# A change to a kernel

A Trainium2 kernel in Tile for eight cores. Each change is traced through the code before it is run; then its result is given, and at the end why.

## The inputs

From the reference program:

~~~python
D_MODEL = 1024
BATCH = 1
SEQ = 512
DEPTH = 1
DEC_BATCH = 1
DEC_SEQ = 1024
PAST_LEN = 128
GRID_W = 64
HEAD_DIM = 64
A_HEADS = 8
A_KV_HEADS = 2
A_GROUP = A_HEADS // A_KV_HEADS
B_HEADS = 8
NA_ROWS_MAX = 8
NA_COLS = 16
Q_BLOCK = 128
D_FF = 4 * D_MODEL
ROPE_THETA = 10000.0
ALPHA = (2 * DEPTH) ** 0.25
BETA = (8 * DEPTH) ** -0.25
EPS = 1e-6
A_Q = A_HEADS * HEAD_DIM
A_KV = A_KV_HEADS * HEAD_DIM
B_W = B_HEADS * HEAD_DIM
N_IN = A_Q + 2 * A_KV + 3 * B_W + 2 * D_MODEL
SPLIT_POINTS = [A_Q, A_Q + A_KV, A_Q + 2 * A_KV, A_Q + 2 * A_KV + B_W,
                A_Q + 2 * A_KV + 2 * B_W, A_Q + 2 * A_KV + 3 * B_W,
                A_Q + 2 * A_KV + 3 * B_W + D_MODEL]
RPB_R = 2 * NA_ROWS_MAX - 1
RPB_C = 2 * NA_COLS - 1
kernel_name = "hybrid_gqa_natten_deepnorm_encoder"
_drawn_inputs = setup_float32
def setup_float32(seed: int = 0) -> dict:
    key = jax.random.key(0)
    ks = jax.random.split(key, 20)
    f32 = jnp.float32
    nrm = lambda k, shape, s: jax.random.normal(k, shape, f32) * s
    return {
        "x_prompt": nrm(ks[0], (BATCH, SEQ, D_MODEL), 1.0),
        "x_sample": nrm(ks[1], (DEC_BATCH, DEC_SEQ, D_MODEL), 1.0),
        "c_prompt": nrm(ks[2], (BATCH, D_MODEL), 1.0),
        "c_sample": nrm(ks[3], (DEC_BATCH, D_MODEL), 1.0),
        "w_ada": nrm(ks[4], (DEPTH, D_MODEL, 6 * D_MODEL), 0.5 * D_MODEL ** -0.5),
        "b_ada": nrm(ks[5], (DEPTH, 6 * D_MODEL), 0.02),
        "w_in": nrm(ks[6], (DEPTH, D_MODEL, N_IN), D_MODEL ** -0.5),
        "q_norm_a": 1.0 + nrm(ks[7], (DEPTH, HEAD_DIM), 0.05),
        "k_norm_a": 1.0 + nrm(ks[8], (DEPTH, HEAD_DIM), 0.05),
        "rpb_b": nrm(ks[9], (DEPTH, B_HEADS, RPB_R, RPB_C), 0.1),
        "w_out_a": nrm(ks[10], (DEPTH, A_Q, D_MODEL), A_Q ** -0.5),
        "w_out_b": nrm(ks[11], (DEPTH, B_W, D_MODEL), B_W ** -0.5),
        "w_out": nrm(ks[12], (DEPTH, D_MODEL, D_MODEL), BETA * D_MODEL ** -0.5),
        "ln_mix_g": 1.0 + nrm(ks[13], (DEPTH, D_MODEL), 0.05),
        "ln_mix_b": nrm(ks[14], (DEPTH, D_MODEL), 0.02),
        "w_ff1": nrm(ks[15], (DEPTH, D_MODEL, D_FF), D_MODEL ** -0.5),
        "w_ff2": nrm(ks[16], (DEPTH, D_FF, D_MODEL), BETA * D_FF ** -0.5),
        "ln_ff_g": 1.0 + nrm(ks[17], (DEPTH, D_MODEL), 0.05),
        "ln_ff_b": nrm(ks[18], (DEPTH, D_MODEL), 0.02),
    }
def setup_float32(seed=0):
    import zlib
    import numpy as np
    out = dict(_drawn_inputs(seed))
    spreads = {}
    factors = {'q_norm_a': 8.0, 'k_norm_a': 8.0, 'rpb_b': 8.0, 'ln_mix_b': 2.807, 'ln_ff_b': 2.909}
    for name, (base, spread) in spreads.items():
        noise = np.random.default_rng([zlib.crc32(name.encode()), seed]).standard_normal(out[name].shape)
        drawn = base * np.exp(spread * noise) if base else spread * noise
        out[name] = __import__('jax').numpy.asarray(drawn.astype(out[name].dtype))
    for name, factor in factors.items():
        out[name] = (out[name] * factor).astype(out[name].dtype)
    return out
def setup_inputs():
    return {k: jnp.asarray(v).astype(jnp.bfloat16) for k, v in setup_float32(0).items()}
~~~

## The kernel

This version passes the check below. Parts that the changes do not touch are left out, as marked.

~~~python
import numpy as np
import ml_dtypes
from concourse import mybir
import concourse.bass as bass
A = mybir.AluOpType
AF = mybir.ActivationFunctionType
AX = mybir.AxisListType.X
BF = mybir.dt.bfloat16
FH = mybir.dt.float16
F32 = mybir.dt.float32
W8 = ("core_a", "core_b", "hbm")
EPS = 1e-6
ALPHA = 2.0 ** 0.25
NEG = -1e30
def input_shard_spec():
    return {
        "x_sample": (None, W8, None),
        "x_prompt": (None, W8, None),
        "w_ada": (None, W8, None),
        "c_prompt": (None, W8),
        "c_sample": (None, W8),
        "rpb_b": (None, W8, None, None),
    }
# ... lines 24 to 41 left out
def _rope():
    out = np.zeros((8, 128, 2, 192), np.float16)
    inv = 1.0 / (10000.0 ** (np.arange(16) * 2.0 / 32))
    for r in range(8):
        t = np.concatenate([np.arange(128) + 128 * r, np.arange(64) + 64 * r])
        ang = np.concatenate([(t // 64)[:, None] * inv[None], (t % 64)[:, None] * inv[None]], -1)
        for d in range(64):
            co, si = np.cos(ang[:, d // 2]), np.sin(ang[:, d // 2])
            for h in (0, 64):
                out[r, d + h, 0] = co
                out[r, d + h, 1] = si if d % 2 == 0 else -si
    return out
def kernel(tc, ins, outs):
    nc = tc.nc
    G = [list(range(8))]
# ... lines 57 to 59 left out
    V, S, P, T = nc.vector, nc.scalar, nc.gpsimd, nc.tensor
    with tc.sbuf_pool(name="sb", bufs=1) as sb, tc.psum_pool(name="pp", bufs=1) as pp, \
            tc.manual_schedule(engines={mybir.EngineType.SP}):
        def st(shape, dt, name, tag=None, bufs=1):
            return sb.tile(shape, dt, name=name, tag=tag or name, bufs=bufs)
        cnt = [0]
        PB = {"S": 3, "ST": 2, "mm": 1, "O": 2}
        def ps(tag):
            cnt[0] += 1
            return pp.tile([128, 512], F32, name=f"ps{cnt[0]}", tag=tag, bufs=PB[tag])
        def mm(out, l, r, start=True, stop=True):
            return T.matmul(out, l, r, start=start, stop=stop, skip_group_check=True)
        rr = [0]
        def evac(out, in_, scale=None, eng=None):
            rr[0] += 1
            e = eng or ("act" if rr[0] % 2 else "dve")
            if e == "act":
                S.activation(out, in_, AF.Copy, scale=1.0 if scale is None else scale)
            elif scale is None:
                V.tensor_copy(out, in_)
            else:
                V.tensor_scalar(out=out, in0=in_, scalar1=float(scale), scalar2=None, op0=A.mult)
        eps = st([128, 1], F32, "eps")
        V.memset(eps[:], EPS)
        S.preload_act_table_set("natural_log_exp_and_others")
        wada1 = st([128, 4096], BF, "wada1", tag="w", bufs=12)
        wada2 = st([128, 4096], BF, "wada2", tag="w", bufs=12)
        cc_ = st([128, 2], BF, "cc_")
        xs = st([128, 1024], BF, "xs")
        xp = st([64, 1024], BF, "xp")
        cst = st([128, 832], BF, "cst")
        rope = st([128, 2, 192], FH, "rope")
# ... lines 92 to 95 left out
        nc.scalar.dma_start(out=cc_[:, 1:2], in_=ins["c_prompt"][0].rearrange("(p o) -> p o", o=1))
        nc.sync.dma_start(out=xs[:], in_=ins["x_sample"][0])
        nc.scalar.dma_start(out=cst[:, 0:128], in_=cst_d[:, 0:128])
        nc.scalar.dma_start(out=wada1[:, 0:2048], in_=ins["w_ada"][0][:, 0:2048])
        nc.sync.dma_start(out=xp[:], in_=ins["x_prompt"][0])
        nc.sync.dma_start(out=rows[0:48], in_=ins["b_ada"][0].rearrange("(a b) -> a b", b=128))
        nc.scalar.dma_start(out=cst[:, 128:832], in_=cst_d[:, 128:832])
        nc.gpsimd.dma_start(out=rpb[0:15], in_=ins["rpb_b"][0, 0])
        nc.gpsimd.dma_start(out=rope[:], in_=rope_d[bass.ds(pid, 1)].rearrange("o p a b -> (o p) a b"))
        for i, nm in enumerate(["q_norm_a", "k_norm_a"]):
            nc.gpsimd.dma_start(out=rows[48 + i:49 + i].rearrange("p (j d) -> p j d", j=2),
                              in_=ins[nm][0:1].unsqueeze(1).to_broadcast([1, 2, 64]))
        ident = cst[:, 0:128]
        ones_d = cst[:, 384:512]
        NB = 12
        wch = {}
        pieces = []
        def wload(key, view, width=4096):
            t = sb.tile([128, 4096], BF, name=f"w_{key}", tag="w", bufs=NB)
# ... lines 115 to 118 left out
            for a, b in ((0, hk), (hk, k)):
                i = nc.sync.dma_start(out=tv[:, a:b], in_=view[:, a:b])
                if len(pieces) >= 2:
                    tc.add_manual_dep(i.ins, pieces[-2].ins.name,
                                      mybir.DependencyInfo(mybir.DependencyClass.Sync, mybir.DependencyReason.DATA),
                                      reason="")
                pieces.append(i)
            wch[key] = tv
        win_v = ins["w_in"][0].rearrange("(k p) n -> p k n", p=128)
        def load_win(j):
            wload(f"in{j}", win_v[:, :, 512 * j:min(4352, 512 * j + 512)])
# ... lines 130 to 137 left out
        XU = st([128, 2, 8, 192], BF, "XU")
        xT, uT = XU[:, 0], XU[:, 1]
        xa = st([128, 8, 192], BF, "xa")
        pcol = st([128, 50], F32, "pcol")
        gcol = st([128, 32], BF, "gcol")
        gcolf = st([128, 32], F32, "gcolf")
        BB = st([128, 960], BF, "BB")
        BU = st([128, 512], BF, "BU")
        raw = st([64, 15, 64], BF, "raw", tag="nb", bufs=2)
        rq = st([128, 2, 192], FH, "rq")
        rk = st([128, 2, 192], FH, "rk")
# ... lines 149 to 153 left out
        ms1 = st([128, 32], F32, "ms1")
        md1 = st([128, 8, 32], F32, "md1")
        mod1 = st([128, 16, 2], F32, "mod1")
        rp4 = st([128, 64], BF, "rp4")
        P.memset(rp4[:], 0.0)
        def tr8(src, n, tag="S"):
            t = ps(tag)
            tb = t[:].bitcast(BF)
            for k in range(8):
                T.transpose(tb[:, n * k:n * k + n], src[0:n, 128 * k:128 * k + 128], ident[0:n, 0:n])
            return tb[:, 0:8 * n].rearrange("p (k n) -> p k n", k=8)
        wz = st([128, 512], BF, "wz", tag="npT", bufs=3)
        V.memset(wz[:], 0.0)
        def warm(n):
            t = ps("mm")
            for i in range(n):
                mm(t[:], wz[:, 0:128], wz[:])
        def startup():
            S.activation(ce[:], cc_[:], AF.Exp, scale=-1.0)
            V.tensor_scalar(out=ce[:], in0=ce[:], scalar1=1.0, scalar2=None, op0=A.add)
            V.reciprocal(out=cf[:], in_=ce[:])
            V.tensor_tensor(out=cs[:], in0=cc_[:], in1=cf[:], op=A.mult)
            warm(10)
            m1 = ps("mm")
            for i in range(16):
                mm(m1[:, 2 * i:2 * i + 2], wada1[:, 128 * i:128 * i + 128], cs[:])
            bs = st([128, 2, 6], F32, "bs")
            mv = st([128, 2], F32, "mv")
            rs_ = st([128, 1], F32, "rs_")
            xhs = st([128, 1024], BF, "xhs")
            xhp = st([64, 1024], BF, "xhp")
            pst = st([64, 4], F32, "pst")
            for j in range(2):
                V.bn_stats(out=bs[:, j], in_=xs[:, 512 * j:512 * j + 512])
            V.bn_aggr(out=mv[:], in_=bs[:].rearrange("p a b -> p (a b)"))
            c1 = V.tensor_copy(ms1[:], m1[:, 0:32])
            tc.add_manual_dep(in1b.ins, c1.ins.name,
                              mybir.DependencyInfo(mybir.DependencyClass.Sync, mybir.DependencyReason.DATA), reason="")
            with tc.collective(replica_groups=G, shared_outs=[md1[:]], sems=1) as cc:
                inc = cc.remote_dma_broadcast_einops(md1[:], ms1[:], remote_sem=cc.sems[0], repeat="R p f -> S p R f")
                cc.wait_inc(cc.sems[0], inc, acquire=[md1[:]])
            S.activation(rs_[:], mv[:, 1:2], AF.Ln, bias=eps[:])
            S.activation(rs_[:], rs_[:], AF.Exp, scale=-0.5)
            S.activation(xhp[:], xp[:], AF.Identity, accum_out=pst[:, 0:1])
            V.tensor_scalar(out=xhs[:], in0=xs[:], scalar1=mv[:, 0:1], scalar2=rs_[:], op0=A.subtract, op1=A.mult)
            V.tensor_scalar(out=pst[:, 0:1], in0=pst[:, 0:1], scalar1=-1.0 / 1024, scalar2=None, op0=A.mult)
            S.activation(xhp[:], xp[:], AF.Square, bias=pst[:, 0:1], accum_out=pst[:, 1:2])
            S.activation(pst[:, 2:3], pst[:, 1:2], AF.Ln, scale=1.0 / 1024, bias=eps[0:64])
            S.activation(pst[:, 2:3], pst[:, 2:3], AF.Exp, scale=-0.5)
            warm(2)
            h = tr8(xhs, 128)
            V.tensor_copy(xT[:, :, 0:128], h)
            pc = ps("O")
            pcb = pc[:].bitcast(BF)
            T.transpose(pcb[:, 0:50], rows[0:50], ident[0:50, 0:50])
            V.tensor_copy(pcol[:], pcb[:, 0:50])
            V.tensor_scalar(out=pcol[:, 8:24], in0=pcol[:, 8:24], scalar1=1.0, scalar2=None, op0=A.add)
            V.tensor_scalar(out=pcol[:, 32:48], in0=pcol[:, 32:48], scalar1=1.0, scalar2=None, op0=A.add)
            rx = tr8(xs, 128, "ST")
            V.tensor_scalar(out=xhp[:], in0=xp[:], scalar1=pst[:, 0:1], scalar2=pst[:, 2:3], op0=A.add, op1=A.mult)
            rxp = tr8(xp, 64, "ST")
            h = tr8(xhp, 64)
            V.tensor_copy(xT[:, :, 128:192], h)
            t = ps("O")
            T.transpose(t[:].bitcast(BF)[0:31, 0:15], rpb[0:15, 0:31], ident[0:15, 0:15])
            for i in range(4):
                V.tensor_copy(rp4[32 * i:32 * i + 31, 15 * i:15 * i + 15], t[:].bitcast(BF)[0:31, 0:15])
            bm = bias_mm()
            V.tensor_reduce(out=mod1[:], in_=md1[:].rearrange("p r (t c) -> p t c r", c=2), axis=AX, op=A.add)
            V.tensor_tensor(out=mod1[:], in0=mod1[:], in1=pcol[:, 0:16].unsqueeze(2).to_broadcast([128, 16, 2]), op=A.add)
            for k in range(8):
                V.tensor_scalar(out=uT[:, k, 0:128], in0=xT[:, k, 0:128], scalar1=mod1[:, 8 + k, 0:1],
                                scalar2=mod1[:, k, 0:1], op0=A.mult, op1=A.add)
                if k < 5:
                    S.activation(uT[:, k, 128:192], xT[:, k, 128:192], AF.Identity, scale=mod1[:, 8 + k, 1:2],
                                 bias=mod1[:, k, 1:2])
                else:
                    P.tensor_scalar(out=uT[:, k, 128:192], in0=xT[:, k, 128:192], scalar1=mod1[:, 8 + k, 1:2],
                                    scalar2=mod1[:, k, 1:2], op0=A.mult, op1=A.add)
            for hf in range(2):
                S.activation(raw[:, :, 32 * hf:32 * hf + 32], bm[hf][0:64, 0:480].rearrange("p (c r) -> p r c", r=15), AF.Copy)
            S.activation(xa[:, :, 0:128], rx, AF.Copy, scale=ALPHA)
            S.activation(xa[:, :, 128:192], rxp, AF.Copy, scale=ALPHA)
            V.tensor_scalar(out=rk[:], in0=rope[:], scalar1=pcol[:, 49:50], scalar2=None, op0=A.mult)
            V.tensor_scalar(out=rq[:], in0=rope[:], scalar1=pcol[:, 48:49], scalar2=0.125, op0=A.mult, op1=A.mult)
        def bias_mm():
            r_ = []
            for hf in range(2):
                t = ps("O")
                for c in range(8):
                    c0 = 32 * hf + 4 * c
                    mm(t[0:64, 60 * c:60 * c + 60], cst[:, 512 + 63 - c0:512 + 127 - c0], rp4[:, 0:60])
                r_.append(t)
            return r_
        def bias_tables():
            mk = cst[0:64, 640:704].unsqueeze(1)
            V.tensor_tensor(out=bbv[0:64], in0=raw[:], in1=mk.to_broadcast([64, 15, 64]), op=A.add)
            V.tensor_copy(bbv[64:128, 1:15], bbv[0:64, 0:14])
            V.tensor_copy(buv[0:64], bbv[0:64, 3:11])
            V.tensor_copy(buv[64:128], bbv[0:64, 3:11])
        def gparams():
            pc = ps("O")
            pcb = pc[:].bitcast(BF)
            T.transpose(pcb[:, 0:32], rows2[0:32], ident[0:32, 0:32])
            S.activation(gcol[:], pcb[:, 0:32], AF.Copy)
            S.activation(gcolf[:], pcb[:, 0:32], AF.Copy)
        P.memset(BB[64:128, 0:64], 0.0)
        SQK = st([128, 2, 8, 192], FH, "SQK")
        sQA, sKA = SQK[0:64, 0], SQK[0:64, 1]
        sQB = st([128, 8, 192], BF, "sQB")
        sKB = st([128, 8, 192], BF, "sKB")
        sV = st([128, 8, 192], BF, "sV")
        qa_s = st([128, 1024], FH, "qa_s")
        qa_p = st([128, 512], FH, "qa_p")
        ka_s = st([128, 1024], FH, "ka_s")
        ka_p = st([128, 512], FH, "ka_p")
        for t_, v_ in ((qa_s, 0.0), (qa_p, 0.0), (ka_s, 256.0), (ka_p, 256.0)):
            V.memset(t_[64:128], v_)
        qb_s = st([128, 1024], BF, "qb_s")
# ... lines 273 to 278 left out
        NM = st([128, 12, 65], FH, "NM")
        V.memset(NM[:], 0.0)
        mxs = st([128, 12, 2], F32, "mxs")
        oSA = st([128, 8, 64], BF, "oSA", tag="md1")
        oSB = st([128, 8, 64], BF, "oSB")
        oPA = st([64, 8, 64], BF, "oPA")
# ... lines 285 to 288 left out
        VT = st([128, 19, 129], BF, "VT")
# ... lines 290 to 293 left out
        def proj(i, tag=None, t=None, k0=0, k1=8):
            if t is None:
                pcy[0] += 1
                t = ps(tag or ("ST", "ST", "mm", "S")[pcy[0] % 4])
            ch = wch[f"in{i // 4}"]
            c = (i % 4) * 128
            for k in range(k0, k1):
                mm(t[:, 0:192], ch[:, k, c:c + 128], uT[:, k], start=(k == 0), stop=(k == 7))
            return t
        rst = {}
        def ropeA(i):
            t = proj(i)
            sq = st([128, 192], BF, f"sq{i}", tag="sq", bufs=2)
            S.activation(sq[:], t[:, 0:192], AF.Square)
            rst[i] = [t, sq]
        def ropeB(i):
            t, sq = rst[i]
            r = ps("O")
            mm(r[:, 0:192], cst[:, 256:384], sq[:])
            rl = st([128, 192], F32, f"rl{i}", tag="rl", bufs=2)
            S.activation(rl[:], r[:, 0:192], AF.Ln, bias=eps[:])
            S.activation(rl[:], rl[:], AF.Exp, scale=-0.5)
            qn = st([128, 192], FH, f"qn{i}", tag="qn", bufs=2)
            V.tensor_tensor(out=qn[:], in0=t[:, 0:192], in1=rl[:], op=A.mult)
            ab = st([128, 2, 192], FH, f"ab{i}", tag="ab", bufs=2)
            tab = rk if i == 4 else rq
            V.tensor_tensor(out=ab[:], in0=qn[:].unsqueeze(1).to_broadcast([128, 2, 192]), in1=tab[:], op=A.mult)
            rst[i] = ab
        def ropeC(i):
            ab = rst[i]
            o = [ps("S"), ps("S")]
            for m_, st_ in ((0, True), (1, False)):
                for h in range(2):
                    c_ = (128, 704)[h] + 64 * m_
                    mm(o[h][0:64, 0:192], cst[:, c_:c_ + 64], ab[:, m_], start=st_, stop=not st_)
            for h in range(2):
                if i == 4:
                    evac(sKA[:, 4 * h], o[h][0:64, 0:192], eng="act")
                    V.tensor_copy(sKA[:, 4 * h + 1:4 * h + 4], sKA[:, 4 * h].unsqueeze(1).to_broadcast([64, 3, 192]))
                else:
                    evac(sQA[:, 2 * i + h], o[h][0:64, 0:192], eng=("act", "dve")[h])
        def bproj(j):
            dst, b, scale = (sQB, 6, 0.125) if j < 4 else (sKB, 10, None)
            t = proj(b + j % 4)
            e = ("act", "dve")[j % 2]
            evac(dst[64:128, 2 * (j % 4)], t[0:64, 0:192], scale, eng=e)
            evac(dst[64:128, 2 * (j % 4) + 1], t[64:128, 0:192], scale, eng=e)
        def vproj(j):
            if j == 0:
                t = proj(5)
                for g_ in range(2):
                    evac(sV[0:64, 4 * g_], t[64 * g_:64 * g_ + 64, 0:192], eng="act")
                    V.tensor_copy(sV[0:64, 4 * g_ + 1:4 * g_ + 4], sV[0:64, 4 * g_].unsqueeze(1).to_broadcast([64, 3, 192]))
            else:
                t = proj(13 + j)
                for g_ in range(2):
                    evac(sV[64:128, 2 * (j - 1) + g_], t[64 * g_:64 * g_ + 64, 0:192], eng=("act", "dve")[j % 2])
        def a2a(pairs):
            outs_ = [d for d, _ in pairs]
            with tc.collective(replica_groups=G, shared_outs=outs_, sems=len(pairs)) as cc:
                incs = []
                for i, (d, s_) in enumerate(pairs):
                    incs.append(cc.remote_dma_broadcast_einops(d, s_, remote_sem=cc.sems[i], rearrange="R p S f -> S p R f"))
                for i, (d, s_) in enumerate(pairs):
                    cc.wait_inc(cc.sems[i], incs[i], acquire=[d])
        def r8(ap):
            return ap.rearrange("p (r f) -> p r f", r=8)
        KD = {"p": (qa_p, ka_p, qb_p, kb_p, 4, 8), "s": (qa_s, ka_s, qb_s, kb_s, 8, 0)}
        def gS(kind, t, j):
            q, k, _, _, nkt, b = KD[kind]
            ix = b + t
            s_ = ps("S")
            mm(s_[:], q[:, 128 * t:128 * t + 128], k[:, 512 * j:512 * j + 512])
            V.tensor_reduce(out=mxs[:, ix, j:j + 1], in_=s_[:], axis=AX, op=A.max)
            if kind == "s" and j == 1:
                V.tensor_tensor(out=mxs[:, ix, 0:1], in0=mxs[:, ix, 0:1], in1=mxs[:, ix, 1:2], op=A.max)
            if kind == "p" or j == 1:
                V.tensor_scalar(out=NM[:, ix, 64:65], in0=mxs[:, ix, 0:1], scalar1=-1.0 / 256, scalar2=None, op0=A.mult)
        def gN(kind, h):
            q, b = KD[kind][0], KD[kind][5]
            t = ps("O")
            for j in range(4):
                mm(t[0:65, 128 * j:128 * j + 128], NM[:, b + 4 * h + j], ident)
            S.activation(q[64:65, 512 * h:512 * h + 512], t[64:65, :], AF.Copy)
        pts = {}
        def gT(kind, h, j):
            q, k = KD[kind][0:2]
            if j == 0:
                pts[kind, h] = st([128, 8, 512], BF, f"pt{kind}{h}", tag="pt", bufs=2)
            s_ = ps("ST")
            mm(s_[:], k[:, 128 * j:128 * j + 128], q[:, 512 * h:512 * h + 512])
            S.activation(pts[kind, h][:, j], s_[:], AF.Exp)
        def o_dst(sd, pd, kind, t):
            if kind == "s":
                return [(slice(0, 128), sd[:, t])]
            return [(slice(0, 64), pd[:, 2 * t]), (slice(64, 128), pd[:, 2 * t + 1])]
# ... lines 390 to 428 left out
        def nprep0():
            V.memset(qb_s[0:64], 0.0)
            V.memset(qb_p[0:64], 0.0)
            V.memset(kb_p[0:64], 0.0)
            V.memset(kb_s[0:64, 960:1024], 0.0)
        def nprep():
            lo = qb_s[0:64].rearrange("p (t h c) -> p t h c", t=8, h=2)[:, 2:6, 1]
            hi = qb_s[64:128].rearrange("p (t h c) -> p t h c", t=8, h=2)[:, 2:6, 1]
            V.tensor_copy(lo, hi)
            V.memset(hi, 0.0)
            V.tensor_copy(kb_s[0:64, 0:960], kb_s[64:128, 64:1024])
        nst = {}
        def win(kind, t):
            r = 2 * t
            rows_ = 16 if kind == "s" else 8
            return r, min(max(r - 4, 0), rows_ - 8), min(max(r - 3, 0), rows_ - 8)
# ... lines 445 to 448 left out
            s_ = ps("S")
# ... lines 450 to 460 left out
        def nE(kind, t):
            ix = KD[kind][5] + t
            p_ = st([128, 512], BF, f"np{ix}", tag="np", bufs=4)
            S.activation(p_[:], nst[ix][:], AF.Exp, bias=nbm[:, ix, 1:2], accum_out=nbm[:, ix, 2:3])
            nst[ix] = p_
        def nT(kind, t):
            ix = KD[kind][5] + t
            tp_ = ps("O")
            tb = tp_[:].bitcast(BF)
            for j in range(4):
                T.transpose(tb[:, 128 * j:128 * j + 128], nst[ix][:, 128 * j:128 * j + 128], ident)
            pT = st([128, 512], BF, f"npT{ix}", tag="npT", bufs=3)
            evac(pT[:], tb[:, 0:512], eng=("act", "dve")[t % 2])
            nst[ix] = pT
        def nPV(kind, t):
# ... lines 476 to 492 left out
            if kind == "s" and not diff:
                V.tensor_tensor(out=oSB[:, t:t + 2], in0=ov[:, :, 0], in1=rb.to_broadcast([128, 2, 64]), op=A.mult)
            else:
                for o_ in range(2):
                    sl = slice(64 * o_, 64 * o_ + 64)
                    if kind == "s":
                        d = oSB[sl, t:t + 2]
                    else:
                        d = oPB[:, 2 * t:2 * t + 4].rearrange("p (t o) d -> p o t d", o=2)[:, o_]
                    V.tensor_tensor(out=d, in0=ov[sl, :, o_ if diff else 0], in1=rb[sl].to_broadcast([64, 2, 64]), op=A.mult)
        ms2 = st([128, 64], F32, "ms2")
        md2 = st([128, 8, 64], F32, "md2", tag="xhs")
        mod2 = st([128, 32, 2], F32, "mod2")
        def mod2_send():
            m2 = ps("O")
            for i in range(32):
                mm(m2[:, 2 * i:2 * i + 2], wada2[:, 128 * i:128 * i + 128], cs[:])
            V.tensor_copy(ms2[:], m2[:, 0:64])
            with tc.collective(replica_groups=G, shared_outs=[md2[:]], sems=1) as cc:
                inc = cc.remote_dma_broadcast_einops(md2[:], ms2[:], remote_sem=cc.sems[0], repeat="R p f -> S p R f")
                cc.wait_inc(cc.sems[0], inc, acquire=[md2[:]])
        def mod2_recv():
            V.tensor_reduce(out=mod2[:], in_=md2[:].rearrange("p r (t c) -> p t c r", c=2), axis=AX, op=A.add)
            V.tensor_tensor(out=mod2[:], in0=mod2[:], in1=pcol[:, 16:48].unsqueeze(2).to_broadcast([128, 32, 2]), op=A.add)
            V.tensor_scalar(out=mod2[:, 0:8], in0=mod2[:, 0:8], scalar1=0.5, scalar2=None, op0=A.mult)
        gps = {}
        def gate(i, hf):
            if hf == 0:
                gps[i] = proj(18 + i, "mm", None, 0, 4)
            else:
                t = proj(18 + i, None, gps[i], 4, 8)
                S.activation(tg[:, i], t[:, 0:192], AF.Tanh, scale=0.5)
        def kview(w, r0, r1, c0, c1):
            return ins[w][0][r0:r1, c0:c1].rearrange("(k p) n -> p k n", p=128)
        for j in range(6, 9):
            load_win(j)
# ... lines 529 to 535 left out
        def at(i, f, *a):
            slots[i].append((f, a))
        D = [("g", "p", t, 0) for t in range(4)]
        g8 = [("g", "s", t, j) for t in range(8) for j in range(2)]
# ... lines 540 to 566 left out
            at(40, gPV, "s", 1, t)
        at(20, a2a, [(r8(oaP[:]), oPA[:]), (r8(obP[:]), oPB[:])])
        at(12, mod2_send)
        at(3, nprep)
        at(24, mod2_recv)
        at(28, gparams)
        fill = [(vproj, (j,)) for j in range(5)] + [(a2a, ([(r8(v_s[:]), sV[:, :, 0:128]), (r8(v_p[:]), sV[:, :, 128:192])],))]
        fill += [(gate, (i, hf)) for i in range(16) for hf in range(2)]
        with tc.manual_schedule(engines={mybir.EngineType.PE, mybir.EngineType.Activation, mybir.EngineType.DVE}):
            startup()
            with nc.named_scope("qkv"):
                ropeA(4)
                bproj(0)
                bproj(1)
                ropeB(4)
                vproj(0)
                ropeA(0)
                ropeA(1)
                ropeC(4)
                ropeB(0)
                ropeA(2)
                ropeB(1)
                ropeC(0)
                ropeA(3)
                ropeB(2)
                ropeC(1)
                bproj(2)
                ropeB(3)
                ropeC(2)
                bproj(3)
                bproj(4)
                ropeC(3)
                a2a([(r8(ka_s[0:64]), sKA[:, :, 0:128]), (r8(qa_s[0:64]), sQA[:, :, 0:128]),
                     (r8(ka_p[0:64]), sKA[:, :, 128:192]), (r8(qa_p[0:64]), sQA[:, :, 128:192])])
                bias_tables()
                nprep0()
                for j in range(5, 8):
                    bproj(j)
                a2a([(r8(qb_s[64:128]), sQB[64:128, :, 0:128]), (r8(kb_s[64:128]), sKB[64:128, :, 0:128]),
                     (r8(qb_p[64:128]), sQB[64:128, :, 128:192]), (r8(kb_p[64:128]), sKB[64:128, :, 128:192])])
                vproj(1)
                vproj(2)
            fill = fill[3:]
            fi = 0
            for i, sl in enumerate(slots):
                n = 3 if i == 1 else 99 if i == 39 else 0 if 2 <= i < 8 else 1
                for _ in range(n):
                    if fi < len(fill):
                        f, a_ = fill[fi]
                        fi += 1
                        with nc.named_scope("F_" + f.__name__):
                            f(*a_)
                for f, a_ in sl:
                    with nc.named_scope(f.__name__):
                        f(*a_)
            oaS = st([128, 512], BF, "oaS", tag="qb_p")
            obS = st([128, 512], BF, "obS", tag="kb_p")
            with nc.named_scope("a2aOs"):
                a2a([(r8(oaS[:]), oSA[:]), (r8(obS[:]), oSB[:])])
            S.preload_act_table_set("natural_log_exp_and_others")
            for j in range(8):
                wload(f"f1{j}", kview("w_ff1", 0, 1024, 512 * j, 512 * j + 512))
            for j in range(8):
                wload(f"f2{j}", kview("w_ff2", 512 * j, 512 * j + 512, 0, 1024))
            cyc = [0]
            def dps():
                cyc[0] += 1
                return ps(("S", "ST", "S", "mm", "S", "ST")[cyc[0] % 6])
            H_ = [st([128, 4096], BF, f"H{i}", tag="pt", bufs=2) for i in range(2)]
            OT_ = [h_[:, 3072:3840].rearrange("p (k n) -> p k n", k=4) for h_ in H_]
            H_ = [h_[:, 0:3072].rearrange("p (k n) -> p k n", k=16) for h_ in H_]
            mix = st([128, 8, 192], BF, "mix", tag="sV")
            Y1 = st([128, 8, 2, 192], BF, "Y1", tag="XU")
            X1 = st([128, 8, 2, 192], BF, "X1", tag="SQK")
            xn = st([128, 8, 192], BF, "xn")
            x1a = st([128, 8, 192], BF, "x1a", tag="sQB")
            u2 = st([128, 8, 192], BF, "u2", tag="sKB")
            m2b = st([128, 16, 2], BF, "m2b")
            GR = {"p": (128, 64, 1), "s": (0, 128, 0), "s0": (0, 64, 0), "s1": (64, 64, 0)}
            def H(i, sl):
                return H_[i // 16][:, i % 16, sl]
            def gsl(grp):
                c0, n, ci = GR[grp]
                return slice(c0, c0 + n), n, ci
            stp = {}
            def stat(grp, y, k):
                sl, n, ci = gsl(grp)
                if k == 0:
                    stp[grp] = ps("O")
                mm(stp[grp][:, 0:2 * n], ones_d, y[:, k, :, sl], start=(k == 0), stop=(k == 7))
            def sqr(y, k, sl):
                S.activation(y[:, k, 1, sl], y[:, k, 0, sl], AF.Square)
            def bn_(col, n):
                return col.unsqueeze(2).to_broadcast([128, 8, n])
            def ln_steps(grp, y, out, gcols, bcols, gf, bf_):
                sl, n, ci = gsl(grp)
                cnt[0] += 1
                u = cnt[0]
                mu = st([128, 128], BF, f"mu{u}", tag="mu", bufs=2)
                mf = st([128, 128], F32, f"mf{u}", tag="mf", bufs=1)
                va = st([128, 128], F32, f"va{u}", tag="va", bufs=2)
                rb = st([128, 128], BF, f"rb{u}", tag="rb", bufs=2)
                def s1():
                    t, t2 = stp[grp][:, 0:n], stp[grp][:, n:2 * n]
                    S.activation(mf[:, 0:n], t[:, 0:n], AF.Square)
                    V.tensor_copy(mu[:, 0:n], t[:, 0:n])
                    V.tensor_tensor(out=va[:, 0:n], in0=t2[:, 0:n], in1=mf[:, 0:n], op=A.subtract)
                def hv(h):
                    return slice(4 * h, 4 * h + 4)
                def b4(ap):
                    return ap[:, 0:n].unsqueeze(1).to_broadcast([128, 4, n])
                def s2(h):
                    if h == 0:
                        S.activation(va[:, 0:n], va[:, 0:n], AF.Ln, bias=eps[:])
                        S.activation(rb[:, 0:n], va[:, 0:n], AF.Exp, scale=-0.5)
                    V.tensor_tensor(out=xn[:, hv(h), sl], in0=y[:, hv(h), 0, sl], in1=b4(mu), op=A.subtract)
                def s3(h):
                    V.tensor_tensor(out=xn[:, hv(h), sl], in0=xn[:, hv(h), sl], in1=b4(rb), op=A.mult)
                def s4(h):
                    for k in (2 * h, 2 * h + 1):
                        S.activation(out[:, k, sl], xn[:, k, sl], AF.Identity, scale=gf[:, k:k + 1], bias=bf_[:, k:k + 1])
                    if h == 0:
                        V.tensor_tensor(out=xn[:, 4:8, sl], in0=xn[:, 4:8, sl], in1=gcols[:, 4:8].unsqueeze(2).to_broadcast([128, 4, n]), op=A.mult)
                    else:
                        V.tensor_tensor(out=out[:, 4:8, sl], in0=xn[:, 4:8, sl], in1=bcols[:, 4:8].unsqueeze(2).to_broadcast([128, 4, n]), op=A.add)
                return [s1] + [lambda f=f, h=h: f(h) for f in (s2, s3, s4) for h in range(2)]
            def mid_steps(grp):
                sl, n, ci = gsl(grp)
                a_ = ln_steps(grp, Y1, X1[:, :, 0], gcol[:, 0:8], gcol[:, 8:16], gcolf[:, 0:8], gcolf[:, 8:16])
                def q(h):
                    if h == 0:
                        S.activation(X1[:, 0:4, 1, sl], X1[:, 0:4, 0, sl], AF.Square)
                    else:
                        V.tensor_tensor(out=X1[:, 4:8, 1, sl], in0=X1[:, 4:8, 0, sl], in1=X1[:, 4:8, 0, sl], op=A.mult)
                        P.tensor_scalar(out=x1a[:, :, sl], in0=X1[:, :, 0, sl], scalar1=ALPHA, scalar2=None, op0=A.mult)
                def m():
                    for k in range(8):
                        stat(grp, X1, k)
                b_ = ln_steps(grp, X1, u2, m2b[:, 8:16, ci], m2b[:, 0:8, ci], mod2[:, 16:24, ci], mod2[:, 8:16, ci])
                return a_ + [lambda: q(0), lambda: q(1)] + [m] + b_
            def attn_out(grp, oa, ob):
                sl, n, ci = gsl(grp)
                steps = []
                def tr():
                    for i, o in ((0, oa), (1, ob)):
                        t = dps()
                        tb = t[:].bitcast(BF)
                        for j in range(4):
                            T.transpose(tb[:, n * j:n * j + n], o[0:n, 128 * j:128 * j + 128], ident[0:n, 0:n])
                        evac(OT_[i][:, :, sl], tb[:, 0:4 * n].rearrange("p (j n) -> p j n", j=4), eng=("act", "dve")[i])
                lagk = 3 if n == 64 else 1
                def op(g4, i, j0, j1):
# ... lines 719 to 725 left out
                    if j1 < 4:
                        return
                    tt = st([128, 512], BF, f"t{i}{grp}{g4}", tag=("np", "npT")[i], bufs=(4, 3)[i])
                    opt[i] = tt[:, 0:4 * n].rearrange("p (j n) -> p j n", j=4)
                    V.scalar_tensor_tensor(out=opt[i], in0=tg[:, 8 * i + 4 * g4:8 * i + 4 * g4 + 4, sl], scalar=1.0,
                                           in1=opp[i][:, 0:4 * n].rearrange("p (j n) -> p j n", j=4), op0=A.add, op1=A.mult)
                    if i:
                        V.tensor_tensor(out=mix[:, 4 * g4:4 * g4 + 4, sl], in0=opt[0], in1=opt[1], op=A.add)
                def wo(f):
                    t = dps()
                    for k in range(8):
                        mm(t[:, 0:n], wch[f"wo{f // 4}"][:, k, 128 * (f % 4):128 * (f % 4) + 128], mix[:, k, sl], start=(k == 0), stop=(k == 7))
                    V.scalar_tensor_tensor(out=Y1[:, f, 0, sl], in0=t[:, 0:n], scalar=mod2[:, f, ci:ci + 1], in1=xa[:, f, sl], op0=A.mult, op1=A.add)
                    sqr(Y1, f, sl)
                    if f >= lagk:
                        stat(grp, Y1, f - lagk)
                def ws():
                    for k in range(8 - lagk, 8):
                        stat(grp, Y1, k)
                opp, opt = {}, {}
                ops = [lambda g4=g4, i=i, h=h: op(g4, i, 2 * h, 2 * h + 2) for g4 in range(2) for i in range(2) for h in range(2)]
                return [tr] + ops + [lambda f=f: wo(f) for f in range(8)], ws
            def ff1(grp):
                sl, n, ci = gsl(grp)
                def t1(i):
                    t = dps()
                    for k in range(8):
                        mm(t[:, 0:n], wch[f"f1{i // 4}"][:, k, 128 * (i % 4):128 * (i % 4) + 128], u2[:, k, sl], start=(k == 0), stop=(k == 7))
                    rl = st([128, 128], BF, f"rl{grp}{i}", tag="rlu", bufs=6)
                    S.activation(rl[:, 0:n], t[:, 0:n], AF.Relu)
                    if grp == "p" and i % 4 == 3:
                        S.activation(H(i, sl), rl[:, 0:n], AF.Square)
                    else:
                        V.tensor_tensor(out=H(i, sl), in0=rl[:, 0:n], in1=rl[:, 0:n], op=A.mult)
                return [lambda i=i: t1(i) for i in range(32)]
            def ff2(grp, row0, o_):
                sl, n, ci = gsl(grp)
                tt = [None]
                st8 = st([64, 8, 6], F32, f"st8{grp}", tag="st8", bufs=1)
                mv = st([64, 4], F32, f"fmv{grp}", tag="fmv", bufs=2)
                def tr(f):
                    if f == 0:
                        tt[0] = ps("O")[:].bitcast(BF)
                    T.transpose(tt[0][0:64, 128 * f:128 * f + 128], Y2[:, f, sl], ident)
                    V.bn_stats(out=st8[:, f], in_=tt[0][0:64, 128 * f:128 * f + 128])
                def t1(f):
                    t = dps()
                    for k in range(32):
                        mm(t[:, 0:n], wch[f"f2{k // 4}"][:, k % 4, 128 * f:128 * f + 128], H(k, sl), start=(k == 0), stop=(k == 31))
                    V.scalar_tensor_tensor(out=Y2[:, f, sl], in0=t[:, 0:n], scalar=mod2[:, 24 + f, ci:ci + 1], in1=x1a[:, f, sl], op0=A.mult, op1=A.add)
                    if f:
                        tr(f - 1)
                def fin():
                    tr(7)
                    V.bn_aggr(out=mv[:, 0:2], in_=st8[:].rearrange("p a b -> p (a b)"))
                    S.activation(mv[:, 2:3], mv[:, 1:2], AF.Ln, bias=eps[0:64])
                    S.activation(mv[:, 2:3], mv[:, 2:3], AF.Exp, scale=-0.5)
                    yc = st([64, 1024], BF, f"yc{grp}", tag="qa_s")
                    ysb = st([64, 1024], BF, f"ysb{grp}", tag="nb", bufs=2)
                    for hf in range(2):
                        c = slice(512 * hf, 512 * hf + 512)
                        V.scalar_tensor_tensor(out=yc[:, c], in0=tt[0][0:64, c], scalar=mv[:, 0:1], in1=gR[:, c], op0=A.subtract, op1=A.mult)
                    for hf in range(2):
                        c = slice(512 * hf, 512 * hf + 512)
                        V.scalar_tensor_tensor(out=ysb[:, c], in0=yc[:, c], scalar=mv[:, 2:3], in1=bR[:, c], op0=A.mult, op1=A.add)
                    ev = [sb.tile([64, 8, 512], BF, name=f"ev{grp}{hf}", tag="w", bufs=NB) for hf in range(2)]
                    with tc.collective(replica_groups=G, shared_outs=[ev[0][:], ev[1][:]], sems=2) as cc:
                        inc = [cc.remote_dma_broadcast_einops(ev[hf][:], ysb[:, 512 * hf:512 * hf + 512], remote_sem=cc.sems[hf],
                                                              repeat="R p f -> S p R f") for hf in range(2)]
                        for hf in range(2):
                            cc.wait_inc(cc.sems[hf], inc[hf], acquire=[ev[hf][:]])
                    tok = o_.shape[1] // 8
                    ov = o_[0].rearrange("(r p) d -> p r d", p=tok)
                    for hf in range(2):
                        nc.sync.dma_start(out=ov[row0:row0 + 64, :, 512 * hf:512 * hf + 512], in_=ev[hf][:])
                return [lambda f=f: t1(f) for f in range(8)], fin
            def run(name, main, side=()):
                side = list(side)
                for i, f in enumerate(main):
                    with nc.named_scope(name):
                        f()
                    for f2 in (side[i] if i < len(side) else ()):
                        with nc.named_scope(name + "_side"):
                            f2()
            V.tensor_copy(m2b[:], mod2[:, 8:24])
            main, tail_ = attn_out("p", oaP, obP)
            run("attn_out_p", main)
            main2, tail2 = attn_out("s", oaS, obS)
            m_ = mid_steps("p")
            run("attn_out_s", main2, [[tail_], [m_[0]], [m_[1]], [m_[2]], [m_[3]], [], [m_[4]], [], [],
                                      [m_[5], m_[6]], [m_[7], m_[8]], [], [m_[9]], [m_[10], m_[11]], [m_[12], m_[13]], [m_[14]], [m_[15], m_[16]]])
            m_ = mid_steps("s")
            m_ = [tail2] + m_[:9] + [None] * 3 + m_[9:]
            run("ff1_p", ff1("p"), [[f] if f else [] for f in m_])
            run("ff1_s", ff1("s"))
            Y2 = st([128, 8, 192], BF, "Y2", tag="XU")
            gR = st([64, 1024], BF, "gR", tag="qb_s")
            bR = st([64, 1024], BF, "bR", tag="kb_s")
            nc.sync.dma_start(out=gR[:], in_=ins["ln_ff_g"][0:1].to_broadcast([64, 1024]))
            nc.sync.dma_start(out=bR[:], in_=ins["ln_ff_b"][0:1].to_broadcast([64, 1024]))
            prev = []
            for grp, row0, o_ in (("s0", 0, outs[1]), ("s1", 64, outs[1]), ("p", 0, outs[0])):
                main, fin = ff2(grp, row0, o_)
                run("ff2_" + grp, main, [prev])
                prev = [fin]
            run("fin", prev)
~~~

## The check

Each version is built for the chip and then run in the instruction-level simulator with its race detector on. The run must end, and the outputs must be finite and agree with the reference within bounds. A version can fail by a data race, a semaphore race, a deadlock, NaN or inf, wrong values, a read of memory that it has not written, or a refusal by the build. The simulator fills memory that was never written with NaN and refuses most reads of bytes that still belong to an earlier tile. Tile gives a tile its slot at its first write; tiles of one tag take their slots in the order in which the code first writes them, while other ready work may be reordered; a deadlock over slots is found when the kernel is built. The race detector takes semaphore waits and drains, with what follows from them, as order. Queue order serves between TensorE's matmuls and transposes, except in the row-tile case below; on another engine it does not order a compute instruction's write after an earlier compute instruction's read, whatever the distance. It also counts as data races, when nothing orders them, two engines on one PSUM bank and 32-partition quadrant, reads included; two matmuls from different row tiles of one tiling mode into one bank and quadrant; and two Pool instructions in which different Q7 cores both read or both write the same 16 partitions, the cores being counted from each operand's start partition. A wait on an engine's compute instruction covers its earlier compute instructions. Most reads of SBUF or PSUM bytes last written under another tensor's name are refused, padding included.

## Change 1, to the kernel above

~~~diff
--- before.py
+++ after.py
@@ -168,6 +168,7 @@
             t = ps("mm")
             for i in range(n):
                 mm(t[:], wz[:, 0:128], wz[:])
+        rawx = []
         def startup():
             S.activation(ce[:], cc_[:], AF.Exp, scale=-1.0)
             V.tensor_scalar(out=ce[:], in0=ce[:], scalar1=1.0, scalar2=None, op0=A.add)
@@ -209,42 +210,37 @@
             V.tensor_copy(pcol[:], pcb[:, 0:50])
             V.tensor_scalar(out=pcol[:, 8:24], in0=pcol[:, 8:24], scalar1=1.0, scalar2=None, op0=A.add)
             V.tensor_scalar(out=pcol[:, 32:48], in0=pcol[:, 32:48], scalar1=1.0, scalar2=None, op0=A.add)
-            rx = tr8(xs, 128, "ST")
             V.tensor_scalar(out=xhp[:], in0=xp[:], scalar1=pst[:, 0:1], scalar2=pst[:, 2:3], op0=A.add, op1=A.mult)
-            rxp = tr8(xp, 64, "ST")
+            rx = tr8(xs, 128)
             h = tr8(xhp, 64)
-            V.tensor_copy(xT[:, :, 128:192], h)
+            rxp = tr8(xp, 64)
+            V.tensor_reduce(out=mod1[:], in_=md1[:].rearrange("p r (t c) -> p t c r", c=2), axis=AX, op=A.add)
+            V.tensor_tensor(out=mod1[:], in0=mod1[:], in1=pcol[:, 0:16].unsqueeze(2).to_broadcast([128, 16, 2]), op=A.add)
             t = ps("O")
             T.transpose(t[:].bitcast(BF)[0:31, 0:15], rpb[0:15, 0:31], ident[0:15, 0:15])
-            for i in range(4):
-                V.tensor_copy(rp4[32 * i:32 * i + 31, 15 * i:15 * i + 15], t[:].bitcast(BF)[0:31, 0:15])
-            bm = bias_mm()
-            V.tensor_reduce(out=mod1[:], in_=md1[:].rearrange("p r (t c) -> p t c r", c=2), axis=AX, op=A.add)
-            V.tensor_tensor(out=mod1[:], in0=mod1[:], in1=pcol[:, 0:16].unsqueeze(2).to_broadcast([128, 16, 2]), op=A.add)
             for k in range(8):
                 V.tensor_scalar(out=uT[:, k, 0:128], in0=xT[:, k, 0:128], scalar1=mod1[:, 8 + k, 0:1],
                                 scalar2=mod1[:, k, 0:1], op0=A.mult, op1=A.add)
+                if k == 1:
+                    V.tensor_copy(xT[:, :, 128:192], h)
                 if k < 5:
                     S.activation(uT[:, k, 128:192], xT[:, k, 128:192], AF.Identity, scale=mod1[:, 8 + k, 1:2],
                                  bias=mod1[:, k, 1:2])
                 else:
                     P.tensor_scalar(out=uT[:, k, 128:192], in0=xT[:, k, 128:192], scalar1=mod1[:, 8 + k, 1:2],
                                     scalar2=mod1[:, k, 1:2], op0=A.mult, op1=A.add)
-            for hf in range(2):
-                S.activation(raw[:, :, 32 * hf:32 * hf + 32], bm[hf][0:64, 0:480].rearrange("p (c r) -> p r c", r=15), AF.Copy)
-            S.activation(xa[:, :, 0:128], rx, AF.Copy, scale=ALPHA)
-            S.activation(xa[:, :, 128:192], rxp, AF.Copy, scale=ALPHA)
+            for i in range(4):
+                V.tensor_copy(rp4[32 * i:32 * i + 31, 15 * i:15 * i + 15], t[:].bitcast(BF)[0:31, 0:15])
+            rawx.extend((rx, rxp))
             V.tensor_scalar(out=rk[:], in0=rope[:], scalar1=pcol[:, 49:50], scalar2=None, op0=A.mult)
             V.tensor_scalar(out=rq[:], in0=rope[:], scalar1=pcol[:, 48:49], scalar2=0.125, op0=A.mult, op1=A.mult)
         def bias_mm():
-            r_ = []
             for hf in range(2):
                 t = ps("O")
                 for c in range(8):
                     c0 = 32 * hf + 4 * c
                     mm(t[0:64, 60 * c:60 * c + 60], cst[:, 512 + 63 - c0:512 + 127 - c0], rp4[:, 0:60])
-                r_.append(t)
-            return r_
+                S.activation(raw[:, :, 32 * hf:32 * hf + 32], t[0:64, 0:480].rearrange("p (c r) -> p r c", r=15), AF.Copy)
         def bias_tables():
             mk = cst[0:64, 640:704].unsqueeze(1)
             V.tensor_tensor(out=bbv[0:64], in0=raw[:], in1=mk.to_broadcast([64, 15, 64]), op=A.add)
@@ -579,6 +575,8 @@
                 bproj(0)
                 bproj(1)
                 ropeB(4)
+                S.activation(xa[:, :, 0:128], rawx[0], AF.Copy, scale=ALPHA)
+                S.activation(xa[:, :, 128:192], rawx[1], AF.Copy, scale=ALPHA)
                 vproj(0)
                 ropeA(0)
                 ropeA(1)
@@ -598,10 +596,11 @@
                 ropeC(3)
                 a2a([(r8(ka_s[0:64]), sKA[:, :, 0:128]), (r8(qa_s[0:64]), sQA[:, :, 0:128]),
                      (r8(ka_p[0:64]), sKA[:, :, 128:192]), (r8(qa_p[0:64]), sQA[:, :, 128:192])])
-                bias_tables()
+                bias_mm()
                 nprep0()
                 for j in range(5, 8):
                     bproj(j)
+                bias_tables()
                 a2a([(r8(qb_s[64:128]), sQB[64:128, :, 0:128]), (r8(kb_s[64:128]), sKB[64:128, :, 0:128]),
                      (r8(qb_p[64:128]), sQB[64:128, :, 128:192]), (r8(kb_p[64:128]), sKB[64:128, :, 128:192])])
                 vproj(1)
@@ -609,7 +608,7 @@
             fill = fill[3:]
             fi = 0
             for i, sl in enumerate(slots):
-                n = 3 if i == 1 else 99 if i == 39 else 0 if 2 <= i < 8 else 1
+                n = 3 if i == 1 else 99 if i == 39 else 0 if i in (2, 5) else 1
                 for _ in range(n):
                     if fi < len(fill):
                         f, a_ = fill[fi]
@@ -760,34 +759,37 @@
                 return [lambda i=i: t1(i) for i in range(32)]
             def ff2(grp, row0, o_):
                 sl, n, ci = gsl(grp)
+                gi = ("s0", "s1", "p").index(grp)
                 tt = [None]
                 st8 = st([64, 8, 6], F32, f"st8{grp}", tag="st8", bufs=1)
                 mv = st([64, 4], F32, f"fmv{grp}", tag="fmv", bufs=2)
                 def tr(f):
                     if f == 0:
                         tt[0] = ps("O")[:].bitcast(BF)
-                    T.transpose(tt[0][0:64, 128 * f:128 * f + 128], Y2[:, f, sl], ident)
+                    T.transpose(tt[0][:, 128 * f:128 * f + 128], Y2[:, gi, f], ident)
                     V.bn_stats(out=st8[:, f], in_=tt[0][0:64, 128 * f:128 * f + 128])
                 def t1(f):
                     t = dps()
                     for k in range(32):
                         mm(t[:, 0:n], wch[f"f2{k // 4}"][:, k % 4, 128 * f:128 * f + 128], H(k, sl), start=(k == 0), stop=(k == 31))
-                    V.scalar_tensor_tensor(out=Y2[:, f, sl], in0=t[:, 0:n], scalar=mod2[:, 24 + f, ci:ci + 1], in1=x1a[:, f, sl], op0=A.mult, op1=A.add)
+                    V.scalar_tensor_tensor(out=Y2[:, gi, f, 0:64], in0=t[:, 0:n], scalar=mod2[:, 24 + f, ci:ci + 1], in1=x1a[:, f, sl], op0=A.mult, op1=A.add)
                     if f:
                         tr(f - 1)
-                def fin():
+                yc = st([64, 1024], BF, f"yc{grp}", tag="qa_s")
+                ysb = st([64, 1024], BF, f"ysb{grp}", tag="nb", bufs=2)
+                C = [slice(0, 512), slice(512, 1024)]
+                def f0():
                     tr(7)
                     V.bn_aggr(out=mv[:, 0:2], in_=st8[:].rearrange("p a b -> p (a b)"))
                     S.activation(mv[:, 2:3], mv[:, 1:2], AF.Ln, bias=eps[0:64])
                     S.activation(mv[:, 2:3], mv[:, 2:3], AF.Exp, scale=-0.5)
-                    yc = st([64, 1024], BF, f"yc{grp}", tag="qa_s")
-                    ysb = st([64, 1024], BF, f"ysb{grp}", tag="nb", bufs=2)
-                    for hf in range(2):
-                        c = slice(512 * hf, 512 * hf + 512)
-                        V.scalar_tensor_tensor(out=yc[:, c], in0=tt[0][0:64, c], scalar=mv[:, 0:1], in1=gR[:, c], op0=A.subtract, op1=A.mult)
-                    for hf in range(2):
-                        c = slice(512 * hf, 512 * hf + 512)
-                        V.scalar_tensor_tensor(out=ysb[:, c], in0=yc[:, c], scalar=mv[:, 2:3], in1=bR[:, c], op0=A.mult, op1=A.add)
+                    V.scalar_tensor_tensor(out=mv[:, 3:4], in0=mv[:, 0:1], scalar=-1.0, in1=mv[:, 2:3], op0=A.mult, op1=A.mult)
+                def f1(h):
+                    S.activation(yc[:, C[h]], tt[0][0:64, C[h]], AF.Identity, scale=mv[:, 2:3], bias=mv[:, 3:4])
+                def f2(h):
+                    V.tensor_tensor(out=yc[:, C[h]], in0=yc[:, C[h]], in1=gR[:, C[h]], op=A.mult)
+                    V.tensor_tensor(out=ysb[:, C[h]], in0=yc[:, C[h]], in1=bR[:, C[h]], op=A.add)
+                def f3():
                     ev = [sb.tile([64, 8, 512], BF, name=f"ev{grp}{hf}", tag="w", bufs=NB) for hf in range(2)]
                     with tc.collective(replica_groups=G, shared_outs=[ev[0][:], ev[1][:]], sems=2) as cc:
                         inc = [cc.remote_dma_broadcast_einops(ev[hf][:], ysb[:, 512 * hf:512 * hf + 512], remote_sem=cc.sems[hf],
@@ -798,7 +800,7 @@
                     ov = o_[0].rearrange("(r p) d -> p r d", p=tok)
                     for hf in range(2):
                         nc.sync.dma_start(out=ov[row0:row0 + 64, :, 512 * hf:512 * hf + 512], in_=ev[hf][:])
-                return [lambda f=f: t1(f) for f in range(8)], fin
+                return [lambda f=f: t1(f) for f in range(8)], [[f0], [lambda: f1(0)], [lambda: f1(1), lambda: f2(0)], [lambda: f2(1), f3]]
             def run(name, main, side=()):
                 side = list(side)
                 for i, f in enumerate(main):
@@ -818,7 +820,8 @@
             m_ = [tail2] + m_[:9] + [None] * 3 + m_[9:]
             run("ff1_p", ff1("p"), [[f] if f else [] for f in m_])
             run("ff1_s", ff1("s"))
-            Y2 = st([128, 8, 192], BF, "Y2", tag="XU")
+            Y2 = st([128, 3, 8, 128], BF, "Y2", tag="XU")
+            V.memset(Y2[:, :, :, 64:128], 0.0)
             gR = st([64, 1024], BF, "gR", tag="qb_s")
             bR = st([64, 1024], BF, "bR", tag="kb_s")
             nc.sync.dma_start(out=gR[:], in_=ins["ln_ff_g"][0:1].to_broadcast([64, 1024]))
@@ -826,6 +829,6 @@
             prev = []
             for grp, row0, o_ in (("s0", 0, outs[1]), ("s1", 64, outs[1]), ("p", 0, outs[0])):
                 main, fin = ff2(grp, row0, o_)
-                run("ff2_" + grp, main, [prev])
-                prev = [fin]
-            run("fin", prev)
+                run("ff2_" + grp, main, prev)
+                prev = fin
+            run("fin", [f for l_ in prev for f in l_])
~~~

### Trace

1. Hunks in order.
- `rawx = []`: a Python list only.
- `startup`: `rx` and `rxp` move from PSUM tag "ST" to "S". The `mod1` reduce and add move up, and the `rp4` copies move down. `V.tensor_copy(xT[:, :, 128:192], h)` moves inside the `k` loop under `if k == 1`. The `raw` and `xa` activations leave, and `rx`, `rxp` go into `rawx`.
- `bias_mm`: evacuates each "O" tile into `raw` itself and returns nothing.
- "qkv" scope: the two `xa` activations come after `ropeB(4)`; `bias_mm()` takes the place of `bias_tables()`, which moves after `bproj(7)`.
- Slot loop: `n` is 0 only for i in (2, 5).
- `ff2`: `Y2` becomes [128, 3, 8, 128], transposes are 128 by 128, and `fin` splits into f0 to f3, spread over the next group's sides.
- `Y2` gets a memset of columns 64:128; the last `run` flattens the list.

2. PSUM tag "S" has 3 buffers. First writes in order: `tr8(xhs)`, `rx`, `tr8(xhp)`, `rxp`, then projections. `rxp` needs the first tile freed; its only reader, `V.tensor_copy(xT[:, :, 0:128], h)`, is earlier and does not depend on `rxp`. Does `rx`, held until after `ropeB(4)`, block PE? `proj` picks ("ST","ST","mm","S")[pcy % 4], so assuming `pcy` starts at 0, `ropeA(4)` takes "ST", `bproj(0)` "mm", `bproj(1)` "S". At that point `rx` and `rxp` hold two buffers, and the `xhp` tile is released by the copy at k == 1. Slots come from a free pool, so `bproj(1)` takes that third one. A strict rotation would instead have made it wait for `rx`, behind `ropeB(4)` on ACT, and that in turn on PE. With the free pool it closes.

3. The `k` loop by hand. The tile is `XU = st([128, 2, 8, 192], BF, "XU")`, with `xT` its half 0 and `uT` half 1. Before the loop, the only write to `xT` is `V.tensor_copy(xT[:, :, 0:128], h)`, columns 0:128.
- k = 0: DVE writes `uT[:, 0, 0:128]` from `xT[:, 0, 0:128]`, which is written. `if k == 1` is false. Since 0 < 5, ACT runs `S.activation(uT[:, 0, 128:192], xT[:, 0, 128:192], AF.Identity, ...)`.
- k = 1: DVE writes `uT[:, 1, 0:128]`, then copies `h` into `xT[:, :, 128:192]` for all eight k; ACT then reads `xT[:, 1, 128:192]`.
- k = 4: ACT reads columns already copied.
- k = 7: Pool reads columns already copied.

4. Question: who writes `xT[:, 0, 128:192]` before the k = 0 activation? In the earlier version the full copy stood ahead of the loop. Here the copy is traced after that activation. Tile derives dependencies from the traced order, so the copy is a write after the read and is held behind it; nothing makes the activation wait for the copy. `XU` is a fresh tile with its own tag and its other half is `uT`; the printed lines contain no memset of it. The left-out lines 149 to 153 stand among tile declarations; no printed line hints at a write to `XU` there. The bytes are 64 bf16 columns, 128 bytes in each of 128 partitions, never written when read. `scale` and `bias` come from `mod1`, which is written above. The fault holds on every core and every schedule.

5. Could it be a race instead? Reader and later writer are on ACT and DVE, and Tile adds the wait for that pair, so order exists; it is the wrong order. The result would be NaN in `uT[:, 0, 128:192]`, which every projection sums over in `mm(t[:, 0:192], ch[:, k, c:c + 128], uT[:, k], ...)`, had the run gone on.

6. `bias_mm` now runs after the first `a2a`; `rp4` is written at the end of `startup`, after `P.memset(rp4[:], 0.0)`. `raw` is written by both halves before `bias_tables` reads it. Both "O" tiles are freed by their activations, which sit right after their matmuls. It closes.

7. `Y2`: 3·8·128 = 3072 elements per partition, as `XU` with 2·8·192 = 3072. Each transpose reads `Y2[:, gi, f]`: columns 0:64 come from `t1(f)`, 64:128 from the memset. Output is 128 partitions, bf16, unit step, 8·128·2 = 2048 bytes, one bank. For "p", n = 64, matching `0:64`. It closes.

8. Split `fin`: f0 of one group runs after `t1(0)` of the next, and the new `st8` is first written in `tr(0)`, inside `t1(1)`, so the one "st8" buffer is free. The old `tt` is held to side 2 while the new one opens in `t1(1)`; "O" has 2 buffers, and `dps` uses none of them. `mv[:, 3:4]` is written by f0 before f1 reads it. `yc` on tag "qa_s" is first written in f1(0); the previous group's last read of its `yc` is in side 3 of an earlier run. It closes.

9. Slot loop: fill items now also run at slots 3, 4, 6 and 7, so the `v` exchange and gates come earlier. `gate` holds the "mm" bank between its halves, and `ps("mm")` has one buffer; consecutive items close each pair and no "mm" projection remains in the fill after `vproj`. Slot contents are partly left out, including attn_out, gPV and nPV, so no more is said.

10. The only certain fault is in step 4: the k = 0 activation reads `xT[:, 0, 128:192]` one trip before `if k == 1` writes it. It lies in startup, ahead of all else. The forecast is a read of never-written memory; the neighbouring reading is that the same read is reported as NaN on the way.

Verdict before the run: it reads memory that it has not written, or goes out of bounds (chance of passing: 3 in 100).

### Result

The version read memory that it had not written, or went out of bounds.

~~~text
concourse.bass_interp.WorkerFailure: Worker process crashed during simulation: 1 (exit code 1), 2 (exit code 1), 3 (exit code 1), 7 (exit code 1), 8 (exit code 1)
Worker 1 raised RuntimeError: Attempt to read data for sbuf tensor XU_148 (id: 23) accessed memory that's uninitialized
(The other workers' errors are in this exception's `raised`, and on stderr.)
~~~

## Trying a fix

Step 4 found this fault. The message's XU_148 is the tile named XU, and its uninitialized bytes are `xT[:, 0, 128:192]`, read by the ACT activation at k = 0 before the copy under `if k == 1`. The copy has to be traced before that first read, while staying behind the first DVE `uT` write.

~~~diff
--- before.py
+++ after.py
@@ -222,5 +222,5 @@
                 V.tensor_scalar(out=uT[:, k, 0:128], in0=xT[:, k, 0:128], scalar1=mod1[:, 8 + k, 0:1],
                                 scalar2=mod1[:, k, 0:1], op0=A.mult, op1=A.add)
-                if k == 1:
+                if k == 0:
                     V.tensor_copy(xT[:, :, 128:192], h)
                 if k < 5:
~~~

With `if k == 0` the copy of `h` fills columns 128:192 for all eight k before the first ACT read, and the reads at k = 1 to 7 follow it as well. The patch adds no tile and no wait cycle: `h` depends only on `xhp`. The remaining risk is a second fault that startup hid, in the PSUM "S" order, the moved `bias_mm`, the earlier fill items among left-out slots, or the split `fin` with its tags "nb" and "qa_s". Chance of passing: 77 in 100.

The patched version passed the check.

The run confirms the cause: the patched version passed, though it was not run on a chip. The patch cures the fault; the copy now precedes the k = 1 DVE write of `uT`. "staying behind the first DVE `uT` write" is no necessity: before the loop also serves. "`h` depends only on `xhp`" is false; its transposes also read `ident[0:n, 0:n]`. The change's other hunks were not tested alone.

## Why change 1 failed

Tile derives dependencies from the traced order: in unrolled code outside a `tile_critical` section, a write traced after a read of the same bytes is held behind that read and can never supply it, whatever the schedule. That it applies here comes from the code's order and the message. Before the change, the copy of all eight k stood ahead of the loop. A chip would be harmed too (not run): `uT[:, 0, 128:192]` would be computed from whatever SBUF held, and every projection sums over it.

The trace in hindsight. Steps 3 and 4 decided it. Step 9 has two false statements. It says that the `v` exchange comes earlier, but after `fill = fill[3:]` the list begins with `vproj(3)`, `vproj(4)` and the `a2a`; slot 0 takes one item and slot 1 takes three in both versions, so the exchange stays at slot 1 with `gate(0, 0)`, and only the items from `gate(0, 1)` on come earlier. It also counts `attn_out` among the slot contents, though it is run after the slot loop. Step 2 rests on an assumed start of `pcy` and on slots coming from a free pool; the patched version settles for this build that no deadlock arises. The failing run shows that the left-out lines 149 to 153 did not write all of the columns of `XU` that were read.

To carry over. When a write is moved into a loop under a condition on the index, run by hand every trip up to the one that meets the condition, and check that every read in those trips of what the write supplies, slice by slice, has its writer earlier in program order.
